# A change to a kernel

A Trainium2 kernel in raw Bass. Each change is traced through the code before it is run; then its result is given, and at the end why.

## The inputs

From the reference program:

~~~python
D_MODEL = 2048
BATCH = 1
SEQ = 256
DEPTH = 1
DEC_BATCH = 8
DEC_SEQ = 8
PAST_LEN = 1024
PAGE_SIZE = 128
HEAD_DIM = 64
RW_WIDTH = D_MODEL // 2
RW_HEADS = RW_WIDTH // HEAD_DIM
AT_WIDTH = D_MODEL - RW_WIDTH
AT_HEADS = AT_WIDTH // HEAD_DIM
MIX_WIDTH = RW_WIDTH + AT_WIDTH
DECAY_LORA = 64
ICLR_LORA = 64
GATE_LORA = 128
GN_EPS = 64e-5
IDX_HEADS = 16
IDX_DIM = 64
TOPK_MAX = 256
Q_BLOCK = 128
N_BUCKETS = 32
MAX_DISTANCE = 128
MEM_TOKENS = 256
X_HEADS = 4
X_HEAD_DIM = 128
X_WIDTH = X_HEADS * X_HEAD_DIM
N_GROUPS = 4
EXPERTS_PER_GROUP = 8
N_EXPERTS = N_GROUPS * EXPERTS_PER_GROUP
TOP_K_EXPERT = 2
D_EXPERT = 512
MOE_BLOCK = 64
NORM_EPS = 1e-6
RW_SPLITS = [RW_WIDTH, 2 * RW_WIDTH, 3 * RW_WIDTH, 3 * RW_WIDTH + DECAY_LORA, 3 * RW_WIDTH + DECAY_LORA + ICLR_LORA]
RW_PROJ = 3 * RW_WIDTH + DECAY_LORA + ICLR_LORA + GATE_LORA
AT_PROJ = 3 * AT_WIDTH + IDX_HEADS * IDX_DIM + IDX_DIM + IDX_HEADS
PROJ_WIDTH = RW_PROJ + AT_PROJ
~~~

The reference program's inputs, by name, type and shape:

~~~text
x_prompt: float32 [1, 256, 2048]
x_sample: float32 [8, 8, 2048]
mem_prompt: float32 [1, 256, 2048]
cache_k: float32 [1, 80, 128, 16, 64]
cache_v: float32 [1, 80, 128, 16, 64]
cache_idx_k: float32 [1, 80, 128, 64]
page_table: int32 [8, 8]
state_wkv: float32 [1, 8, 16, 64, 64]
state_shift: float32 [1, 8, 3328]
cache_mem_k: float32 [1, 8, 256, 4, 128]
cache_mem_v: float32 [1, 8, 256, 4, 128]
g_mix: float32 [1, 2048]
w_in: float32 [1, 2048, 7504]
mu_shift: float32 [1, 3328]
rw_w0: float32 [1, 1024]
rw_w2: float32 [1, 64, 1024]
rw_a0: float32 [1, 1024]
rw_a2: float32 [1, 64, 1024]
rw_g2: float32 [1, 128, 1024]
rw_kk: float32 [1, 1024]
rw_ka: float32 [1, 1024]
rw_rk: float32 [1, 16, 64]
rw_ln_g: float32 [1, 1024]
rw_ln_b: float32 [1, 1024]
w_out: float32 [1, 2048, 2048]
g_cross: float32 [1, 2048]
g_mem: float32 [1, 2048]
w_cq: float32 [1, 2048, 512]
w_ck: float32 [1, 2048, 512]
w_cv: float32 [1, 2048, 512]
w_co: float32 [1, 512, 2048]
g_ffn: float32 [1, 2048]
w_rg: float32 [1, 2048, 4]
b_rg: float32 [1, 4]
w_re: float32 [1, 2048, 32]
b_re: float32 [1, 32]
w_e1: float32 [1, 32, 2048, 512]
w_e3: float32 [1, 32, 2048, 512]
w_e2: float32 [1, 32, 512, 2048]
rel_bias: float32 [32, 16]
g_final: float32 [2048]
~~~

## The kernel

This version passes the check below. Parts that the changes do not touch are left out, as marked.

~~~python
import math
from contextlib import ExitStack
import numpy as np
import concourse.bass as bass
from concourse import mybir
F32 = mybir.dt.float32
I32 = mybir.dt.int32
ALU = mybir.AluOpType
ACT = mybir.ActivationFunctionType
AXX = mybir.AxisListType.X
P = 128
D = 2048
KT = D // P
SP_, SS = 256, 64
TOK = SP_ + SS
DB, T = 8, 8
TILES = [(0, 128), (128, 128), (256, 64)]
HD = 64
NH = 16
HP = NH // 2
RWT = 26
# ... lines 22 to 27 left out
CP, CS = 32, 8
PAST, PAGE, NPG = 1024, 128, 8
KEYS = PAST + SS
NEG = -1.0e30
XW, XH, MEM = 512, 4, 256
NE, NG, EPG, DE = 32, 4, 8, 512
# ... lines 34 to 37 left out
TOPK_P, TOPK_S = 64, 256
# ... lines 39 to 47 left out
def consts():
# ... lines 49 to 78 left out
    cns = np.where((bq[:, None] // T == bq[None, :] // T) & (bq[None, :] % T <= bq[:, None] % T), 0, NEG)
    hq = np.arange(P)
    rep = np.stack([(bq[:, None] // T == b) & (bq[:, None] % T == hq[None, :] % T) for b in range(DB)], 1)
    reph = np.zeros((P, P))
    reph[64:80] = np.arange(NH)[:, None] == hq[None, :] // T
    dqq = hq[:, None] % T == bq[None, :] % T
    at, parts = 0, []
    for n, a in [("cn", cn), ("cns", pad(cns)), ("rep", pad(rep)), ("reph", reph), ("dqq", dqq), ("iota", p[:, None])]:
# ... lines 87 to 98 left out
    dist = np.maximum(PAST + T - 1 - np.arange(REV), 0)
# ... lines 100 to 106 left out
def cdw(cd, n):
    return cd[:, CW[n][0]:CW[n][0] + CW[n][1]]
# ... lines 109 to 112 left out
def build(nc, I, O, C):
    st = ExitStack()
    with st:
        def keep(name, shape, dt=F32):
            return st.enter_context(nc.sbuf_tensor(name, shape, dt))
        sems = Semaphores(nc, st)
        sem, pool_dma_sem = sems.new, sems.of_pool_dma
        bank = [st.enter_context(nc.psum_tensor(f"bank{i}", [P, 512], F32)) for i in range(8)]
# ... lines 121 to 123 left out
        pcol = lambda n: prm[:, PRM[n][0] // P, PRM[n][0] % P:PRM[n][0] % P + PRM[n][1]]
        fr = keep("fr", [P, RWT, TOK])
        x1 = keep("x1", [P, 3, D])
        xf = x1[:, :, :].rearrange("p t d -> p (t d)")
        ph = (nc, pool_dma_sem, sem, bank, cm, cw, pcol, prm, fr, sems.retire)
        rev_d = nc.dram_tensor("rev_d", (NH, REV), F32, kind="Internal").ap()
# ... lines 130 to 147 stand in the diff
                         iqs=view(wf, 10880, DB, HP, 2, T), wts=view(wf, 11904, 576), nm=view(wf, 12480, 2, SP_))
                S["ki"] = fr[:, 13:, :].rearrange("p n c -> p (n c)")[:, 0:DB * NPG * HD].rearrange("p (b n d) -> p b n d", b=DB, n=NPG)
                pj = Projection(sems, bank, wproj, S["ht"], S["fa"], fr, I["w_in"][0].rearrange("(kt p) n -> p kt n", p=P))
                project(ph, I, C, pj, rev_d, tp_d, bs_d, S)
# ... lines 152 to 160 stand in the diff
                R = {"t": [al(f"t{i}", [P, HP, TOK])[:, :, :] for i in range(1, 7)] + [al("ar", [P, 2, HP, TOK])], **A}
                R["al"] = al
                rwkv_prepare(ph, I, O, C, mkv_d, R)
                sems.next_stage()
                rwkv_core(ph, I, O, ao_d, R)
                sems.next_stage()
                rwkv_finish(ph, I, O, C, R)
                sems.next_stage()
            with ExitStack() as tmp:
                al = lambda n, s, d=F32: tmp.enter_context(nc.sbuf_tensor(n, s, d))
                S = {"mk": al("mk", [P, 2, XW]), "mv": al("mv", [P, 2, XW]), "mkt": al("mkt", [P, XH, MEM]), "qt": al("qt", [P, XH, TOK]),
                     "ckk": al("ckk", [P, 4, 2, XW]), **A}
                mix_out(ph, I, O, mkv_d, S)
                sems.next_stage()
                cross(ph, I, O, S)
                sems.next_stage()
        with ExitStack() as tmp:
            al = lambda n, s, d=F32: tmp.enter_context(nc.sbuf_tensor(n, s, d))
            S = {"x1": x1, "hn": al("hn", [P, 3, D]), "cmo": al("cmo", [P, CONSTS["c_moe"].shape[1]]), "c_moe": C["c_moe"],
                 "gates": al("gates", [P, 3, NE]), "slot": al("slot", [P, 3, NE]), "rounds": al("rounds", [P, 1], I32),
                 "gx": al("gx", [P, KT]), "w": al("wexp", [P, RING, 2, 4 * DE]), "s_w": [sems.lasting(f"wexp_in{i}") for i in range(RING)]}
            route(ph, I, S)
            sems.next_stage()
            experts(ph, I, S)
            sems.next_stage()
            finish(ph, I, O, S)
class Semaphores:
# ... lines 188 to 194 left out
    def lasting(self, name):
        return self.kept.enter_context(self.nc.semaphore(name))
# ... lines 197 to 213 left out
def norm_to_features(ph, tag, x, sizes, gain, ht, wait_x, tb, scratch, out=None, by_row=False):
    nc, pool_dma_sem, sem, bank, cm, cw, pcol, prm, fr, retire = ph
# ... lines 216 to 228 left out
    def dve(v):
# ... lines 230 to 240 left out
        for t, m in enumerate(sizes):
            for q in range(KT // 4):
# ... lines 243 to 245 left out
                v.tensor_tensor(ht[:, 4 * q:4 * q + 4, 128 * t:128 * t + m],
                                bank[tb[q % 2]][:, 0:4 * m].rearrange("p (a m) -> p a m", a=4),
                                gain[:, 4 * q:4 * q + 4].unsqueeze(2).to_broadcast([P, 4, m]), ALU.mult).then_inc(tpr, 1)
# ... lines 249 to 264 left out
class Projection:
    def __init__(self, sems, bank, w, ht, fa, fr, win):
        self.bank, self.w, self.ht, self.win = bank, w, ht, win
        self.s_w = [sems.lasting("win0_in"), sems.lasting("win1_in")]
        self.made, self.taken = sems.lasting("f_made"), sems.lasting("f_taken")
# ... lines 270 to 310 left out
def project(ph, I, C, pj, rev_d, tp_d, bs_d, S):
    nc, pool_dma_sem, sem, bank, cm, cw, pcol, prm, fr, retire = ph
    ht, ss, cd, pti, ki, ci = S["ht"], S["ss"], S["cd"], S["pti"], S["ki"], I["cache_idx_k"][0]
# ... lines 314 to 317 left out
        al = lambda n, s, d=F32: tmp.enter_context(nc.sbuf_tensor(n, s, d))
# ... lines 319 to 340 left out
    with nc.Block() as block:
        @block.sync
        def _(sp):
            for t, (t0, m) in enumerate(TILES):
                src = I["x_prompt"][0] if t < 2 else I["x_sample"].rearrange("b t d -> (b t) d")
                sp.dma_start(x[:m, t, :], src[t0 % SP_:t0 % SP_ + m, :]).then_inc(s_x[t], 16)
                if t == 0:
                    sp.dma_start(cm[:, :], C["c_main"]).then_inc(s_c, 16)
# ... lines 349 to 353 left out
            sp.dma_start(bk, C["c_bkt"]).then_inc(s_bk, 16)
            sp.dma_start(rb[:, :], I["rel_bias"]).then_inc(s_bk, 16)
            sp.dma_start(cd[:, :], C["c_dsa"]).then_inc(s_cd, 16)
            sp.dma_start(pti[:, :], I["page_table"].rearrange("b n -> (b n)").unsqueeze(0)).then_inc(s_pt, 16)
            sp.wait_ge(s_pt, 16)
            for c in range(4):
                for i in range(NPG * DB // 4 * c, NPG * DB // 4 * (c + 1)):
                    load_page(sp, I, pti, ki[:, i // NPG, i % NPG, :], ci, i).then_inc(s_ki, 16)
# ... lines 362 to 366 left out
            sp.wait_ge(s_ki, 16 * NPG * DB)
# ... lines 368 to 373 left out
        def _(a):
            load_params(a, by_act, s_prin[1])
            act_n(a)
            for i in range(3):
                pj.take(a, i + 1)
                a.wait_ge(rv_made, i + 1)
                a.activation(rv[:, 512 * i:512 * i + 512], bank[5][:NH, :], ACT.Copy).then_inc(rv_read, 1)
            pj.take(a, K0)
        @block.vector
        def _(v):
# ... lines 384 to 389 left out
            v.tensor_copy(ss[:, :, :], bank[4][:, 0:208].rearrange("p (b c) -> p b c", b=DB)).then_inc(ss_done, 1)
        @block.tensor
        def _(e):
# ... lines 393 to 402 left out
            for i in range(3):
# ... lines 404 to 408 left out
                e.matmul(bank[5][:NH, :], rb[:, :], bk[:, 512 * i:512 * i + 512], start=True, stop=True).then_inc(rv_made, 1)
# ... lines 410 to 416 left out
def load_recurrent_constants(sp, I, C, S):
    wf, s_lora = S["wf"], S["s_lora"]
    sp.dma_start(view(wf, LORA["w2a2"], NH * HD, rows=64), I["rw_w2"][0]).then_inc(s_lora, 16)
    sp.dma_start(wf[64:P, LORA["w2a2"]:LORA["w2a2"] + NH * HD], I["rw_a2"][0]).then_inc(s_lora, 16)
    sp.dma_start(view(wf, LORA["heads"], CONSTS["c_heads"].shape[1]), C["c_heads"]).then_inc(s_lora, 16)
    sp.dma_start(view(wf, MEMX, 2, D), I["mem_prompt"][0].rearrange("(t p) d -> p t d", p=P)).then_inc(S["s_memx"], 16)
    sp.dma_start(view(wf, LORA["g2"], NH * HD), I["rw_g2"][0]).then_inc(s_lora, 16)
def load_memory_weights(sp, I, S, c):
    dst = view((S["wf"], S["xf"])[c % 2], MEMW[c % 2], KT, PCH)
    src = I[("w_ck", "w_cv")[c // 2]][0].rearrange("(kt p) n -> p kt n", p=P)[:, :, PCH * (c % 2):PCH * (c % 2) + PCH]
    sp.dma_start(dst, src).then_inc(S["s_wm"][c % 2], 16)
def rwkv_prepare(ph, I, O, C, mkv_d, R):
    nc, pool_dma_sem, sem, bank, cm, cw, pcol, prm, fr, retire = ph
    t1, t2, t3, t4, t5, t6, ar = R["t"]
    wf, s_lora, s_memx, s_wm = R["wf"], R["s_lora"], R["s_memx"], R["s_wm"]
    with ExitStack() as tmp:
        al = lambda n, s, d=F32: tmp.enter_context(nc.sbuf_tensor(n, s, d))
# ... lines 434 to 452 left out
    with nc.Block() as block:
        @block.sync
        def _(sp):
# ... lines 456 to 459 left out
            for i, n in enumerate(("mk_p", "mv_p")):
                sp.wait_ge(mem_taken, 4 * i + 4)
                sp.dma_start(mkv_d[i], mkv[:, i, :, :]).then_inc(s_mkv, 16)
                for t in range(2):
                    sp.dma_start(O[n][0, 0].rearrange("s h d -> s (h d)")[P * t:P * t + P, :], mkv[:, i, t, :]).then_inc(s_mkv, 16)
            retire(sp)
        @block.vector
        def _(v):
# ... lines 468 to 479 left out
            v.wait_ge(nb_read, HP)
# ... lines 481 to 507 left out
        def _(a):
# ... lines 509 to 527 left out
            a.activation(nr[:, :], bank[4][0:NH, 0:TOK], ACT.Sqrt).then_inc(nr_root, 1)
# ... lines 529 to 554 left out
        def _(e):
            at = [0]
            def memory(count):
                for _ in range(count):
                    g, k = divmod(at[0], KT)
                    c, t = divmod(g, 2)
                    if k == 0:
                        e.wait_ge(s_wm[c % 2], 16 * (c // 2 + 1))
# ... lines 563 to 568 left out
            e.wait_ge(s_memx, 16)
# ... lines 570 to 576 left out
            e.wait_ge(s_lora, 64)
# ... lines 578 to 612 left out
def rwkv_core(ph, I, O, ao_d, R):
    nc, pool_dma_sem, sem, bank, cm, cw, pcol, prm, fr, retire = ph
# ... lines 615 to 618 left out
        al = lambda n, s, d=F32: tmp.enter_context(nc.sbuf_tensor(n, s, d))
# ... lines 620 to 689 left out
    with nc.Block() as block:
        @block.sync
        def _(sp):
# ... lines 693 to 702 left out
            sp.dma_start(fr[:, 8:16, :], ao_d).then_inc(R["s_ao"], 16)
# ... lines 704 to 707 left out
        def _(g):
# ... lines 709 to 719 left out
            for k, f0, gi, hg, ti, t0, m, q, hp in quads():
# ... lines 721 to 733 left out
                for dst, col in ((bx, 1), (vx, 3)):
                    for p_ in range(2):
                        g.tensor_tensor(dst[:, p_, 0:E, :], tm[:, p_, col, :].unsqueeze(1).to_broadcast([P, E, P]), em, ALU.mult).then_inc(bv_spread, 1)
# ... lines 737 to 788 left out
        def _(v):
# ... lines 790 to 794 left out
            def chain(gi, place):
                for part, cg, c in parts(gi, place):
                    hg, ti = GROUPS[cg]
                    t0, _ = TILES[ti]
                    C = CP if ti < 2 else CS
# ... lines 800 to 825 left out
                    v.tensor_tensor(yt[:, 4 * hg:4 * hg + 4, t0 + C * c:t0 + C * (c + 1)],
                                    bank[CHB][:, 0:4 * C].rearrange("p (a t) -> p a t", a=4),
                                    qys[:, buf, 1, :, C * c:C * (c + 1)], ALU.add).then_inc(y_read, 1)
                    n["ready"] += 1
                    v.wait_ge(st_ready, n["ready"])
            for k, f0, gi, hg, ti, t0, m, q, hp in quads():
                two = cw("ab16" if ti < 2 else "ab8").rearrange("s (a t) -> s a t", a=2)
                low = cw("lo16" if ti < 2 else "lo8")
                for i in range(2 if ti == 2 else 0):
                    v.wait_ge(ab_made, 6 * k + 2 * i + 2)
                    v.tensor_tensor((ab, ak)[i][:, :, :, 0:m], bank[2 + 2 * i][:, :].rearrange("s (h a t) -> s h a t", h=4, a=2),
                                    two.unsqueeze(1).to_broadcast([P, 4, 2, m]), ALU.mult).then_inc(ab_read, 2)
                if ti == 2:
                    v.wait_ge(ab_made, 6 * k + 6)
                    v.tensor_tensor(a1[:, :, 0:m], bank[6][:, 0:4 * m].rearrange("s (h t) -> s h t", h=4),
                                    low.unsqueeze(1).to_broadcast([P, 4, m]), ALU.mult).then_inc(ab_read, 2)
                for i in range(4 if ti < 2 else 0):
                    v.wait_ge(ab_made, 6 * k + i + 1)
                    dst = (ab, ak)[i // 2]
                    v.tensor_tensor(dst[:, i % 2::2, :, 0:SS],
                                    bank[2 + i][:, 0:4 * SS].rearrange("s (h a t) -> s h a t", h=2, a=2),
                                    two.unsqueeze(1).to_broadcast([P, 2, 2, SS]), ALU.mult).then_inc(ab_read, 1)
                for i in range(2 if ti < 2 else 0):
                    v.wait_ge(ab_made, 6 * k + 5 + i)
                    v.tensor_tensor(a1[:, i::2, 0:SS], bank[(6, 1)[i]][:, 0:2 * SS].rearrange("s (h t) -> s h t", h=2),
                                    low.unsqueeze(1).to_broadcast([P, 2, SS]), ALU.mult).then_inc(ab_read, 1)
# ... lines 852 to 869 left out
                for h in range(4):
                    v.tensor_tensor(wx[:, h, 0:ne, :], xx[:, h, HD:P].unsqueeze(1).to_broadcast([P, ne, HD]), em, ALU.mult).then_inc(w_spread, 1)
# ... lines 872 to 897 left out
        def _(e):
            n = {"step": 0, "ready": 0, "load": 0, "export": 0}
            half = lambda z, h: z[HD * (h % 2):HD * (h % 2) + HD]
            def chain(gi, place):
                for part, cg, c in parts(gi, place):
                    hg, ti = GROUPS[cg]
                    C = CP if ti < 2 else CS
# ... lines 905 to 943 left out
            for k, f0, gi, hg, ti, t0, m, q, hp in quads():
# ... lines 945 to 1002 left out
                for it in range(nit):
# ... lines 1004 to 1007 left out
                    lo = (lambda h: a1[:, h, 0:SS]) if it == 0 else (lambda h: pw[:, (it - 1) % 2, 1, h, 0:SS])
# ... lines 1009 to 1109 left out
def rwkv_finish(ph, I, O, C, R):
    nc, pool_dma_sem, sem, bank, cm, cw, pcol, prm, fr, retire = ph
# ... lines 1112 to 1120 left out
    with nc.Block() as block:
        @block.sync
        def _(sp):
            sp.dma_start(heads[:, :], C["c_heads"]).then_inc(s_c, 16)
# ... lines 1125 to 1161 left out
        def _(a):
# ... lines 1163 to 1167 left out
            a.activation(nr[:, :], bank[4][0:NH, 0:TOK], ACT.Sqrt, scale=1.0 / HD, bias=epsb[0:NH, 0:1]).then_inc(s_read, 1)
# ... lines 1169 to 1185 left out
def dsa_select(ph, I, O, pj, rev_d, tp_d, bs_d, S):
    nc, pool_dma_sem, sem, bank, cm, cw, pcol, prm, fr, retire = ph
    fa, ik2, vtp, vts, ikw, nm, cd, iqs, wts, ki, nms = [S[n] for n in ("fa", "ik2", "vtp", "vts", "ikw", "nm", "cd", "iqs", "wts", "ki", "nms")]
# ... lines 1189 to 1193 left out
    with ExitStack() as tmp:
        al = lambda n, s, d=F32: tmp.enter_context(nc.sbuf_tensor(n, s, d))
        m8 = al("m8", [P, 8])
        need = al("need", [P, 1])
        cum = al("cum", [P, KEYS])
        one = al("one", [P, 1])
    rl, acc, rln, wsc = view(S["xf"], 4096, 2, SP_), view(S["xf"], 4608, 2, SP_), view(S["xf"], 5120, DB, SS), view(S["xf"], 5872, 2, NH)
    sc, turns = view(S["wf"], 12992, KEYS, rows=SS), view(S["wf"], 14080, 2, KEYS)
# ... lines 1202 to 1215 left out
    with nc.Block() as block:
        @block.sync
        def _(sp):
# ... lines 1219 to 1225 left out
            sp.dma_start(tp_d, bass.AP(rev_d.tensor, PAST + T - 1 - P, [[REV, NH], [-1, P], [1, 3 * P]])).then_inc(s_rv, 16)
            sp.dma_start(bs_d[:, :, 0:PAST], bass.AP(rev_d.tensor, T - 1, [[REV, NH], [-1, T], [1, PAST]])).then_inc(s_rv, 16)
            for b in range(DB):
                sp.dma_start(bs_d[:, :, PAST + T * b:PAST + T * b + T], bass.AP(rev_d.tensor, L, [[REV, NH], [-1, T], [1, T]])).then_inc(s_rv, 16)
# ... lines 1230 to 1241 left out
        def _(g):
            for b in range(DB):
                if b >= 2:
                    g.wait_ge(kit_made, 2 * (b - 1))
                g.tensor_copy(kd[:, b % 2, :, :, :], ki[:, b, :, :].unsqueeze(2).to_broadcast([P, NPG, 2, HD])).then_inc(kd_done, 1)
        @block.tensor
        def _(e):
            for t, (t0, m) in enumerate(TILES):
                e.transpose(bank[t][:m, 0:80], fa[:80, 32, t0:t0 + m], cw("ident")[:80, :80]).then_inc(ikw_made, 1)
            e.matmul(bank[5][:, 0:SS], cdw(cd, "reph")[64:80, :], fa[64:80, 32, SP_:], start=True, stop=True).then_inc(wt_made, 1)
# ... lines 1252 to 1308 left out
        def _(a):
# ... lines 1310 to 1329 left out
            for b in range(DB):
                for i, (c0, c1) in enumerate(cols):
# ... lines 1332 to 1334 left out
                    a.activation(srl[:, c0:c1], bank[2 + i][:, :], ACT.Relu).then_inc(srelu_done, 1)
# ... lines 1336 to 1351 left out
        def _(v):
            d = chain_of(v, dch)
            d(v.memset(one[:, :], 1.0))
# ... lines 1355 to 1357 left out
            d(v.tensor_scalar(wsc[:, :, :], ikw[:, 0:2, HD:HD + NH], IDXW, None, ALU.mult))
# ... lines 1359 to 1364 left out
            for n in range(NH):
                accumulate(n)
            d(v.memset(iqs[:, :, :, :, :], 0.0))
            for p_ in range(2):
                r = slice(HD * p_, HD * p_ + HD)
                ins = v.tensor_copy(iqs[r, :, :, p_, :], fa[r, 24:32, SP_:].rearrange("p h (b q) -> p b h q", q=T))
# ... lines 1371 to 1374 left out
            v.tensor_tensor(wts[:, :].rearrange("p (b x) -> p b x", x=72)[:, :, 0:T], bank[5][:, 0:SS].rearrange("p (b q) -> p b q", q=T),
                            cdw(cd, "dqq").rearrange("p (b q) -> p b q", q=T), ALU.mult).then_inc(wts_ready, 1)
            for n in range(NH, 2 * NH):
                accumulate(n)
            for qt in range(2):
                nk = P * (qt + 1)
                cn = cdw(cd, "cn")[:, SP_ * qt:SP_ * qt + nk]
                scp = acc[:, qt, 0:nk]
                d(v.tensor_tensor(scp, scp, cn, ALU.add))
                for r in range(top_turns(TOPK_P)):
                    top_turn(v, d, r, scp, turns, m8, TOPK_P, nk, P)
                top_mask(v, d, scp, m8, turns[:, 0, 0:nk], turns[:, 1, 0:nk], cum[:, 0:nk], one[:, 0:1].to_broadcast([P, nk]), need, TOPK_P, nm[:, qt, 0:nk], P)
                d(v.tensor_tensor(nm[:, qt, 0:nk], nm[:, qt, 0:nk], cn, ALU.min))
            v.wait_ge(new_made, 1)
            v.scalar_tensor_tensor(sc[:, PAST:], bank[4][:SS, 0:SS], IDXW, cdw(cd, "cns")[0:SS, :], ALU.mult, ALU.add).then_inc(sc_read, 1)
            v.wait_ge(sc_made, DB)
            for i, (c0, c1) in enumerate(cols):
                v.tensor_scalar(sc[:, c0:c1], bank[5 + i][:SS, :], IDXW, None, ALU.mult).then_inc(sc_read, 1)
# ... lines 1393 to 1400 stand in the diff
    src = sc if r == 0 else wk[:rows, (r - 1) % 2, 0:nk]
    d(v.max(m8[:rows, :], src))
    if r < top_turns(topk) - 1:
        d(v.match_replace(wk[:rows, r % 2, 0:nk], m8[:rows, :], src, NEG * 3))
def top_mask(v, d, sc, m8, gt, eq, cum, ones, need, topk, out, rows):
    last = (topk - 1) % 8
    least = m8[:rows, last:last + 1]
    d(v.tensor_scalar(gt, sc, least, None, ALU.is_gt))
    d(v.tensor_scalar(eq, sc, least, None, ALU.is_equal))
    d(v.tensor_reduce(need[:rows, :], gt, AXX, ALU.add))
    d(v.tensor_scalar(need[:rows, :], need[:rows, :], -1.0, float(topk), ALU.mult, ALU.add))
    d(v.tensor_tensor_scan(cum, ones, eq, 0.0, ALU.mult, ALU.add))
    d(v.scalar_tensor_tensor(eq, cum, need[:rows, :], eq, ALU.is_le, ALU.mult))
# ... lines 1414 to 1420 stand in the diff
        al = lambda n, s, d=F32: tmp.enter_context(nc.sbuf_tensor(n, s, d))
        sm = al("sm", [P, 3, 2, 2])
    bp, lg, pt = view(S["wf"], 12992, 2, 2, SP_), view(S["wf"], 14016, 2, 2, SP_), view(S["wf"], 15040, 2, 4, P)
    s_bp = [sem("bias_in0"), sem("bias_in1")]
    bm_done, qk_made, lg_done, mx_done, ex_done, rc_done = [sem("p_" + n) for n in ("bm", "qk", "logits", "max", "exp", "recip")]
    nrm, pt_made, pt_read, o_made, o_read, qkn_done = [sem("p_" + n) for n in ("norm", "turned", "taken", "o", "o_read", "sample_qk_kept")]
    units = [(qt, hp) for qt in range(2) for hp in range(HP)]
    fill = (FILL_PROMPT - FILL_PROMPT0) // len(units) // 2
    def normalize(g, n):
        nk = P * (units[n][0] + 1)
        g.wait_ge(rc_done, n + 1)
        g.tensor_tensor(lg[:, n % 2, :, 0:nk], lg[:, n % 2, :, 0:nk], sm[:, 2, n % 2, :].unsqueeze(2).to_broadcast([P, 2, nk]), ALU.mult).then_inc(nrm, 1)
    def take(a, n):
        qt, hp = units[n]
        a.wait_ge(pt_made, n + 1)
        a.activation(pt[:, n % 2, :, :].rearrange("p (h j) q -> p h j q", h=2)[:, :, 0:qt + 1, :],
                     bank[4][:, :].rearrange("p (h j q) -> p h j q", h=2, j=2)[:, :, 0:qt + 1, :], ACT.Copy).then_inc(pt_read, 1)
        a.wait_ge(o_made, n + 1)
        a.activation(ao[:, hp, P * qt:P * qt + P], bank[6][:, 0:P], ACT.Copy).then_inc(o_read, 1)
# ... lines 1440 to 1445 stand in the diff
                if n >= 2:
                    sp.wait_ge(lg_done, 2 * (n - 1))
                src = tp_d[2 * hp:2 * hp + 2, :, P * (1 - qt):P * (1 - qt) + nk].rearrange("h p s -> p h s")
# ... lines 1449 to 1454 stand in the diff
        @block.gpsimd
        def _(g):
            for n, (qt, hp) in enumerate(units):
                nk = P * (qt + 1)
                g.wait_ge(s_bp[n % 2], 16 * (n // 2 + 1))
                g.tensor_tensor(bp[:, n % 2, :, 0:nk], bp[:, n % 2, :, 0:nk], nm[:, qt, 0:nk].unsqueeze(1).to_broadcast([P, 2, nk]), ALU.add).then_inc(bm_done, 1)
# ... lines 1461 to 1464 left out
        def _(e):
            def qk(n):
                qt, hp = units[n]
                nk = P * (qt + 1)
                if n >= 2:
                    e.wait_ge(lg_done, 2 * (n - 1))
# ... lines 1471 to 1475 left out
            for n, (qt, hp) in enumerate(units):
# ... lines 1477 to 1482 left out
                for p_ in range(2):
                    for j in range(qt + 1):
                        ins = e.transpose(bank[4][:, (2 * p_ + j) * P:(2 * p_ + j + 1) * P], lg[:, n % 2, p_, j * P:(j + 1) * P], cw("ident"))
# ... lines 1486 to 1496 left out
        def _(a):
            for n, (qt, hp) in enumerate(units):
                nk = P * (qt + 1)
                a.wait_ge(mx_done, n + 1)
                for p_ in range(2):
                    a.activation(lg[:, n % 2, p_, 0:nk], lg[:, n % 2, p_, 0:nk], ACT.Exp, bias=sm[:, 0, n % 2, p_:p_ + 1],
# ... lines 1503 to 1509 left out
        def _(v):
            for n, (qt, hp) in enumerate(units):
                nk = P * (qt + 1)
                v.wait_ge(bm_done, n + 1)
                if n >= 2:
                    v.wait_ge(pt_made, n - 1)
                for p_ in range(2):
                    v.wait_ge(qk_made, 2 * n + p_ + 1)
                    v.scalar_tensor_tensor(lg[:, n % 2, p_, 0:nk], bank[2 * (n % 2) + p_][:, 0:nk], HD ** -0.5, bp[:, n % 2, p_, 0:nk],
                                           ALU.mult, ALU.add).then_inc(lg_done, 1)
                v.wait_ge(lg_done, 2 * n + 2)
                v.tensor_reduce(sm[:, 0, n % 2, :], lg[:, n % 2, :, 0:nk], AXX, ALU.max, negate=True).then_inc(mx_done, 1)
                if n == 1:
                    v.tensor_copy(S["qn"][:, :, :], fa[:, 0:8, SP_:]).then_inc(qkn_done, 1)
# ... lines 1524 to 1534 stand in the diff
    with ExitStack() as tmp:
        al = lambda n, s, d=F32: tmp.enter_context(nc.sbuf_tensor(n, s, d))
        qs = al("qs", [P, 1152])
        diff = al("diff", [P, 2, TOK])
        sm = al("ssm", [P, 4])
    wf = S["wf"]
    vp, kp, ktr = view(S["xf"], 0, VPN, AT), view(wf, 0, NPG, AT), view(wf, 8192, HP, 512)
    pt, bs, lg, om = view(wf, 12288, 9, P), view(wf, 13440, KEYS), view(wf, 14528, KEYS), view(wf, 15616, 2 * P)
# ... lines 1543 to 1548 stand in the diff
    s_k = [sem(f"k_pages_in{i}") for i in range(2)]
    s_v = [pool_dma_sem(f"v_pages_in{i}") for i in range(VPN // 2)]
    ck = I["cache_k"][0].rearrange("n p h d -> n p (h d)")
    cv = I["cache_v"][0].rearrange("n p h d -> n p (h d)")
    cols = KEY_COLS[0:2]
    ktr_made, ktr_read, qs_ready, qk_grp, new_made, new_kept = [sem("a_" + n) for n in ("k_turned", "k_taken", "q_spread", "qk_group", "new_logits", "new_kept")]
    lg_done, mx_done, ex_done, rc_done, nrm = [sem("a_" + n) for n in ("logits", "max", "exp", "recip", "norm")]
# ... lines 1556 to 1567 left out
    with nc.Block() as block:
        @block.sync
        def _(sp):
            def keys(b):
                for i in range(2):
                    if b:
                        sp.wait_ge(ktr_made, 16 * (b - 1) + 8 * i + 8)
                    for n in range(4):
                        load_page(sp, I, pti, kp[:, 4 * i + n, :], ck, NPG * b + 4 * i + n).then_inc(s_k[i], 16)
                    if b:
                        pj.load(sp, pj.free_chunks(tiles_by(at_turns(b - 1) + 8 * i + 7)))
            keys(0)
# ... lines 1580 to 1585 stand in the diff
            sp.wait_ge(ktr_made, 16 * DB)
            load_recurrent_constants(sp, I, C, S)
            sp.wait_ge(qk_grp, 4 * DB)
            load_memory_weights(sp, I, S, 0)
            sp.wait_ge(sho_sb, 3)
            sp.dma_start(O["shift_p"][0, 0].rearrange("(c p) -> c p", p=P), shw[0:26, 0, :]).then_inc(s_sho, 16)
            dst = O["shift_s"][0].rearrange("b (c p) -> (b c) p", p=P)
            for g in range(2):
                sp.dma_start(dst[104 * g:104 * g + 104, :], shw[:, 1 + g, :]).then_inc(s_sho, 16)
            sp.wait_ge(o_read, 4 * DB)
            sp.dma_start(ao_d[:, :, SP_:], ao[:, :, :]).then_inc(s_ao, 16)
            retire(sp)
            sp.wait_ge(s_ao, 16)
# ... lines 1599 to 1606 stand in the diff
                    load_page(g, I, pti, vp[:, 2 * (m % (VPN // 2)) + n, :], cv, 2 * m + n).then_inc(s_v[m % (VPN // 2)], 16)
        @block.tensor
        def _(e):
            def new_logits(b):
# ... lines 1611 to 1617 stand in the diff
                ins.then_inc(new_made, 1)
# ... lines 1619 to 1633 stand in the diff
                    i, y = divmod(turn, 8)
                    g = 16 * b + turn
                    hp = HPS[y]
                    if y == 0:
                        e.wait_ge(s_k[i], 64 * (b + 1))
                    if g >= 2:
# ... lines 1640 to 1649 left out
            for b in range(DB):
# ... lines 1651 to 1656 left out
                for c in range(3):
                    if 3 * b + c >= 1:
                        e.wait_ge(pt_read, 3 * b + c)
                    for n in range(4 * c, min(4 * c + 4, 9)):
                        w = P if n < 8 else SS
                        ins = e.transpose(bank[5][:w, (n % 4) * P:(n % 4 + 1) * P], lg[:, n * P:n * P + w], cw("ident"))
# ... lines 1663 to 1691 left out
        def _(a):
# ... lines 1693 to 1699 left out
            def exponent(b):
                a.wait_ge(mx_done, b + 1)
                a.activation(lg[:, :], lg[:, :], ACT.Exp, bias=sm[:, 0:1], accum_out=sm[:, 1:2]).then_inc(ex_done, 1)
            take_keys(0)
            exponent(0)
            for b in range(DB):
# ... lines 1706 to 1716 left out
                for p_ in range(2):
                    for c in range(2):
                        r = slice(HD * p_, HD * p_ + HD)
                        a.activation(ao[r, c:8:2, T * b:T * b + T],
                                     bank[7][r, (2 + c) * P:(3 + c) * P].rearrange("p (j x q) -> p j x q", x=4, q=T)[:, :, 2 * c + p_, :], ACT.Copy).then_inc(o_read, 1)
# ... lines 1722 to 1728 left out
        def _(v):
            def spread(b):
                if b:
                    v.wait_ge(qk_grp, 4 * b)
                for p_ in range(2):
                    r = slice(HD * p_, HD * p_ + HD)
                    v.tensor_copy(qs[r, :].rearrange("p (h x) -> p h x", x=144)[:, :, T * p_:T * p_ + T], qn[r, :, T * b:T * b + T]).then_inc(qs_ready, 1)
            def keep_new(b):
                v.wait_ge(new_made, b + 1)
                v.scalar_tensor_tensor(lgn[:, :], bank[5][:, 0:SS], HD ** -0.5, bs[:, PAST:], ALU.mult, ALU.add).then_inc(new_kept, 1)
            d = chain_of(v, shift_ch)
            def shift(g):
                c0, n = 2 * g, 2
                v.wait_ge(pj.taken, ATT + c0 + n)
                v.tensor_copy(sho[:, :, c0:c0 + n], fr[:, c0:c0 + n, SP_ - 1:TOK:8].rearrange("p c i -> p i c")).then_inc(sho_ready, 1)
                f, dd = fr[:, c0:c0 + n, :], diff[:, 0:n, :]
                fs_, ds = f[:, :, SP_:].rearrange("p c (b t) -> p c b t", t=T), dd[:, :, SP_:].rearrange("p c (b t) -> p c b t", t=T)
                v.tensor_tensor(dd[:, :, 1:SP_], f[:, :, 0:SP_ - 1], f[:, :, 1:SP_], ALU.subtract)
                v.tensor_scalar(dd[:, :, 0], f[:, :, 0], -1.0, None, ALU.mult)
                v.tensor_tensor(ds[:, :, :, 1:T], fs_[:, :, :, 0:T - 1], fs_[:, :, :, 1:T], ALU.subtract)
                d(v.tensor_tensor(ds[:, :, :, 0], ss[:, :, c0:c0 + n].rearrange("p b c -> p c b"), fs_[:, :, :, 0], ALU.subtract))
                d(v.tensor_tensor(dd, dd, pcol("mu_shift")[:, c0:c0 + n].unsqueeze(2).to_broadcast([P, n, TOK]), ALU.mult))
                v.wait_ge(sho_ready, g + 1)
                d(v.tensor_tensor(f, f, dd, ALU.add))
            v.memset(qs[:, :], 0.0).then_inc(qs_zero, 1)
            v.wait_ge(qs_zero, 1)
            spread(0)
            v.wait_ge(s_bs, 16)
            keep_new(0)
# ... lines 1758 to 1766 stand in the diff
                v.tensor_copy(lg[:, PAST:], lgn[:, :]).then_inc(lg_done, 1)
                v.wait_ge(lg_done, 3 * b + 3)
                v.tensor_reduce(sm[:, 0:1], lg[:, :], AXX, ALU.max, negate=True).then_inc(mx_done, 1)
                if b + 1 < DB:
                    keep_new(b + 1)
# ... lines 1772 to 1774 left out
                v.tensor_scalar(lg[:, :], lg[:, :], sm[:, 2:3], None, ALU.mult).then_inc(nrm, 1)
                for g in SHIFTS.get(b, ()):
                    shift(g)
def mix_out(ph, I, O, mkv_d, S):
    nc, pool_dma_sem, sem, bank, cm, cw, pcol, prm, fr, retire = ph
    x1, mk, mv, mkt, qt_, ckk = S["x1"], S["mk"], S["mv"], S["mkt"], S["qt"], S["ckk"]
    with ExitStack() as tmp:
        al = lambda n, s, d=F32: tmp.enter_context(nc.sbuf_tensor(n, s, d))
# ... lines 1783 to 1794 left out
    with nc.Block() as block:
# ... lines 1796 to 1826 left out
        def _(v):
            v.memset(eps, EPS).then_inc(n_eps, 1)
            v.wait_ge(S["s_x1"], 48)
            def keep(t):
                m = TILES[t][1]
                for q in range(KT // 4):
                    v.wait_ge(n_turned, 4 * t + q + 1)
                    v.tensor_tensor(ht[:, 4 * q:4 * q + 4, P * t:P * t + m], bank[4 + q % 3][:, 0:4 * m].rearrange("p (a m) -> p a m", a=4),
                                    pcol("g_cross")[:, 4 * q:4 * q + 4].unsqueeze(2).to_broadcast([P, 4, m]), ALU.mult).then_inc(n_kept, 1)
# ... lines 1836 to 1904 left out
def cross(ph, I, O, S):
    nc, pool_dma_sem, sem, bank, cm, cw, pcol, prm, fr, retire = ph
    x1, mk, mv, mkt, qt_, ckk = S["x1"], S["mk"], S["mv"], S["mkt"], S["qt"], S["ckk"]
    cvv, wco = view(S["wf"], 8192, 4, 2, XW), view(S["wf"], 0, XH, D)
    with ExitStack() as tmp:
        al = lambda n, s, d=F32: tmp.enter_context(nc.sbuf_tensor(n, s, d))
# ... lines 1911 to 1913 left out
        lg = al("clg", [P, 4, 4, MEM])
# ... lines 1915 to 1917 left out
    qk_made, lg_done, mx_done, ex_done, rc_done, nrm = [sem("c_" + n) for n in ("qk", "logits", "max", "exp", "recip", "norm")]
# ... lines 1919 to 1927 left out
    with nc.Block() as block:
# ... lines 1929 to 1935 left out
        def _(a):
            for b in range(4):
                a.dma_start(cvv[:, b, :, :], cvd[b]).then_inc(s_v, 16)
            def exponent(n):
                a.wait_ge(mx_done, n + 1)
                for j in range(nh(UN[n])):
                    a.activation(lg[:, n, j, :], lg[:, n, j, :], ACT.Exp, bias=sm[:, n, 0, j:j + 1], accum_out=sm[:, n, 1, j:j + 1]).then_inc(ex_done, 1)
# ... lines 1943 to 1976 left out
        def _(e):
# ... lines 1978 to 1983 left out
            def sample_logits(n):
                e.wait_ge(lg_done, n)
# ... lines 1986 to 2057 left out
        def _(v):
            v.memset(qx[:, :, :], 0.0).then_inc(qx_zero, 1)
            v.wait_ge(qx_zero, 1)
            for b in range(DB):
                v.tensor_copy(qx[:, b, :].rearrange("p (h x) -> p h x", x=40)[:, :, 0:T], qt_[:, :, SP_ + T * b:SP_ + T * b + T]).then_inc(qx_ready, 1)
            def softmax(n):
                u = UN[n]
                if u[0] == "p":
# ... lines 2066 to 2068 left out
                    ins.then_inc(lg_done, 1)
                else:
                    v.wait_ge(qk_made, 4 + 4 * (u[1] + 1))
                    v.tensor_scalar(lg[:, n, 0, :], bank[LGB[n][0]][:, 0:MEM], P ** -0.5, None, ALU.mult).then_inc(lg_done, 1)
                v.wait_ge(lg_done, n + 1)
                w = nh(u)
                v.tensor_reduce(sm[:, n, 0, 0:w], lg[:, n, 0:w, :], AXX, ALU.max, negate=True).then_inc(mx_done, 1)
# ... lines 2076 to 2078 left out
                v.tensor_tensor(lg[:, n, 0:w, :], lg[:, n, 0:w, :], sm[:, n, 2, 0:w].unsqueeze(2).to_broadcast([P, w, MEM]), ALU.mult).then_inc(nrm, 1)
# ... lines 2080 to 2093 left out
def route(ph, I, S):
    nc, pool_dma_sem, sem, bank, cm, cw, pcol, prm, fr, retire = ph
    x1, hn, cmo, gates, slot, rounds = S["x1"], S["hn"], S["cmo"], S["gates"], S["slot"], S["rounds"]
    with ExitStack() as tmp:
        al = lambda n, s, d=F32: tmp.enter_context(nc.sbuf_tensor(n, s, d))
# ... lines 2099 to 2101 left out
        lo = al("rlog", [P, 3, NG + NE])
# ... lines 2103 to 2107 left out
        m8 = al("rm8", [P, 3, 8])
        gt = al("rgt", [P, 3, NE])
        eq = al("req", [P, 3, NE])
        cum = al("rcum", [P, 3, NE])
        ex = al("rex", [P, 3, NE])
        ws = al("rws", [P, 3])
        need = al("rneed", [P, 1])
# ... lines 2115 to 2124 left out
    with nc.Block() as block:
# ... lines 2126 to 2165 left out
        def _(v):
# ... lines 2167 to 2189 left out
            v.tensor_tensor(ex[:, :, :], el, m8[:, :, 0:1].to_broadcast([P, 3, NE]), ALU.subtract).then_inc(subs, 1)
# ... lines 2191 to 2210 left out
def load_expert_unit(sp, I, S, p, u, ahead=0):
# ... lines 2212 to 2229 left out
def experts(ph, I, S):
    nc, pool_dma_sem, sem, bank, cm, cw, pcol, prm, fr, retire = ph
# ... lines 2232 to 2236 left out
        al = lambda n, z: tmp.enter_context(nc.sbuf_tensor(n, z, F32))
# ... lines 2238 to 2254 left out
    with nc.Block() as block:
# ... lines 2256 to 2285 left out
        def _(v):
            mine = lambda z, q: z[:, :, bass.DynSlice(4 * q, 4)].unsqueeze(3).to_broadcast([P, 3, 4, SLOTS])
            cut = lambda z: z.rearrange("p t (e s) -> p t e s", e=4)
            def onehots(r, q):
                v.tensor_tensor(cut(oh), cmw(cmo, "iota_slots").unsqueeze(1).unsqueeze(1).to_broadcast([P, 3, 4, SLOTS]), mine(slot, q), ALU.is_equal).then_inc(oh_ready, 1)
                v.wait_ge(oh_ready, r * QUADS + (q + 1))
            def take_rows(r, q, buf, h):
                for i in range(4):
                    v.wait_ge(xg_made, (r * QUADS + q) * 8 + (4 * h + i + 1))
                    k = first_k(h, i)
                    v.tensor_tensor(xg[buf][:, k:k + 3:2, :], bank[GB[i // 2][i % 2]][:, :].rearrange("p (k s) -> p k s", k=2),
                                    S["gx"][:, k:k + 3:2].unsqueeze(2).to_broadcast([P, 2, QS]), ALU.mult).then_inc(xg_read, 1)
# ... lines 2298 to 2436 left out
def finish(ph, I, O, S):
    nc, pool_dma_sem, sem, bank, cm, cw, pcol, prm, fr, retire = ph
    x1 = S["x1"]
    with ExitStack() as tmp:
        al = lambda n, s, d=F32: tmp.enter_context(nc.sbuf_tensor(n, s, d))
# ... lines 2442 to 2449 left out
    with nc.Block() as block:
        @block.sync
        def _(sp):
# ... lines 2453 to 2455 left out
            for t in range(2):
                sp.wait_ge(fo, t + 1)
                sp.dma_start(O["y_p"][0, P * t:P * t + P, :], x1[:, t, :]).then_inc(s_o, 16)
# ... lines 2459 to 2517 left out
~~~

## The check

Each version is built for the chip and then run in the instruction-level simulator with its race detector on. The run must end, and the outputs must be finite and agree with the reference within bounds. A version can fail by a data race, a semaphore race, a deadlock, NaN or inf, wrong values, a read of memory that it has not written, or a refusal by the build. The simulator fills memory that was never written with NaN and refuses most reads of bytes that still belong to an earlier tile.

## Change 1, to the kernel above

~~~diff
--- before.py
+++ after.py
@@ -130,18 +130,19 @@
         tp_d = nc.dram_tensor("tp_d", (NH, P, 3 * P), F32, kind="Internal").ap()
         bs_d = nc.dram_tensor("bs_d", (NH, T, KEYS), F32, kind="Internal").ap()
         ao_d = nc.dram_tensor("ao_d", (P, HP, TOK), F32, kind="Internal").ap()
+        nm_d = nc.dram_tensor("nm_d", (SS, PAST), F32, kind="Internal").ap()
         mkv_d = nc.dram_tensor("mkv_d", (2, P, 2, XW), F32, kind="Internal").ap()
         with ExitStack() as work_scope:
             work = work_scope.enter_context(nc.sbuf_tensor("work", [P, 16384], F32))
             wf = work[:, :]
             A = {"xf": xf, "wf": wf, "x1": x1, "s_rv": sems.lasting("bias_rows_out"), "s_aop": sems.lasting("prompt_attention_out"),
-                 "s_lora": sems.lasting("lora_in"), "s_memx": sems.lasting("mem_in"), "s_wm": [sems.lasting(f"wmem{i}_in") for i in range(2)],
+                 "s_nm": sems.lasting("sample_mask_out"), "s_bm": sems.lasting("sample_mask_in"), "s_lora": sems.lasting("lora_in"), "s_memx": sems.lasting("mem_in"), "s_wm": [sems.lasting(f"wmem{i}_in") for i in range(2)],
                  "s_wlow": [sems.lasting(f"wmix{i}_low_in") for i in range(2)], "s_whigh": [sems.lasting(f"wmix{i}_high_in") for i in range(2)],
                  "s_x1": sems.lasting("x1_in"), "s_ao": sems.lasting("attention_in"), "s_mkv": sems.lasting("mem_out"), "s_so": [sems.of_pool_dma(f"so_out{i}") for i in range(2)], "s_wco": sems.lasting("wco_in"), "s_ck": [sems.lasting(f"ckk_in{i}") for i in range(4)]}
             with ExitStack() as tmp:
                 al = lambda n, s, d=F32: tmp.enter_context(nc.sbuf_tensor(n, s, d))
                 S = {"vts": al("vts", [SS, AT]), "cd": al("cd", [P, CONSTS["c_dsa"].shape[1]]), "qn": al("qn", [P, HP, SS]), "kn": al("kn", [P, HP, SS]),
-                     "pti": al("pti", [1, DB * NPG], I32), "nms": al("nms", [SS, KEYS]), "aos": al("aos", [P, HP, SS]), "ss": al("ss", [P, DB, RWT]), **A}
+                     "pti": al("pti", [1, DB * NPG], I32), "nms": al("nms", [P, KEYS]), "aos": al("aos", [P, HP, SS]), "ss": al("ss", [P, DB, RWT]), **A}
                 S["ht"] = al("ht", [P, KT, TOK])
                 wproj = al("w", [P, 2, KT, PCH])
                 S.update(vtp=view(xf, 0, 2, AT), aop=view(xf, 2048, HP, SP_), ikw=view(xf, 5632, 3, 80), fa=view(wf, 0, ATT, TOK), ik2=view(wf, 10560, TOK),
@@ -152,9 +153,9 @@
                 sems.next_stage()
                 dsa_select(ph, I, O, pj, rev_d, tp_d, bs_d, S)
                 sems.next_stage()
-                dsa_prompt(ph, I, O, pj, tp_d, ao_d, S)
+                dsa_prompt(ph, I, O, pj, tp_d, ao_d, nm_d, S)
                 sems.next_stage()
-                sample_attention(ph, I, O, C, pj, bs_d, ao_d, S)
+                sample_attention(ph, I, O, C, pj, bs_d, nm_d, ao_d, S)
                 sems.next_stage()
             with ExitStack() as tmp:
                 al = lambda n, s, d=F32: tmp.enter_context(nc.sbuf_tensor(n, s, d))
@@ -1393,8 +1394,8 @@
             v.wait_ge(sc_read, 3)
             for r in range(top_turns(TOPK_S)):
                 top_turn(v, d, r, sc[:, :], turns, m8, TOPK_S, KEYS, SS)
-            top_mask(v, d, sc[:, :], m8, turns[0:SS, 0, :], turns[0:SS, 1, :], cum[0:SS, :], one[0:SS, 0:1].to_broadcast([SS, KEYS]), need, TOPK_S, nms[:, :], SS)
-            d(v.tensor_tensor(nms[:, PAST:], nms[:, PAST:], cdw(cd, "cns")[0:SS, :], ALU.min))
+            top_mask(v, d, sc[:, :], m8, turns[0:SS, 0, :], turns[0:SS, 1, :], cum[0:SS, :], one[0:SS, 0:1].to_broadcast([SS, KEYS]), need, TOPK_S, nms[0:SS, :], SS)
+            d(v.tensor_tensor(nms[0:SS, PAST:], nms[0:SS, PAST:], cdw(cd, "cns")[0:SS, :], ALU.min))
 def top_turns(topk):
     return -(-topk // 8)
 def top_turn(v, d, r, sc, wk, m8, topk, nk, rows):
@@ -1414,7 +1415,7 @@
     d(v.tensor_tensor(gt, gt, eq, ALU.add))
     if out is not None:
         d(v.tensor_scalar(out, gt, -1.0, -NEG, ALU.add, ALU.mult))
-def dsa_prompt(ph, I, O, pj, tp_d, ao_d, S):
+def dsa_prompt(ph, I, O, pj, tp_d, ao_d, nm_d, S):
     nc, pool_dma_sem, sem, bank, cm, cw, pcol, prm, fr, retire = ph
     fa, vt, nm, ao = S["fa"], S["vtp"], S["nm"], S["aop"]
     with ExitStack() as tmp:
@@ -1440,6 +1441,7 @@
     with nc.Block() as block:
         @block.sync
         def _(sp):
+            sp.dma_start(nm_d, S["nms"][0:SS, 0:PAST]).then_inc(S["s_nm"], 16)
             sp.wait_ge(S["s_rv"], 16 * (3 + DB))
             for n, (qt, hp) in enumerate(units):
                 nk = P * (qt + 1)
@@ -1449,6 +1451,8 @@
                 sp.dma_start(bp[:, n % 2, :, 0:nk], src).then_inc(s_bp[n % 2], 16)
                 pj.load(sp, pj.free_chunks(ATT + (FILL_PROMPT0 + 2 * max(0, n - 1) * fill) // KT))
             pj.load(sp, pj.free_chunks(ATT + FILL_PROMPT // KT))
+            sp.wait_ge(S["s_nm"], 16)
+            load_masks(sp, nm_d, S, 0)
             sp.wait_ge(o_read, len(units))
             sp.dma_start(ao_d[:, :, 0:SP_], ao[:, :, :]).then_inc(S["s_aop"], 16)
             retire(sp)
@@ -1524,11 +1528,13 @@
                     v.tensor_copy(S["kn"][:, :, :], fa[:, 8:16, SP_:]).then_inc(qkn_done, 1)
                 v.wait_ge(ex_done, 2 * n + 2)
                 v.reciprocal(sm[:, 2, n % 2, :], sm[:, 1, n % 2, :]).then_inc(rc_done, 1)
+def load_masks(sp, nm_d, S, b):
+    sp.dma_start(S["nms"][:, 0:PAST], bass.AP(nm_d.tensor, PAST * T * b, [[0, NH], [PAST, T], [1, PAST]])).then_inc(S["s_bm"], 16)
 def load_page(sp, I, pti, dst, src, i):
     page = sp.value_load(pti[0:1, i:i + 1], min_val=0, max_val=I["cache_k"].shape[1] - 1)
     return sp.dma_start(dst, src[bass.DynSlice(page, 1), :, :].squeeze(0))
 KEY_COLS = [(0, 512), (512, 1024), (1024, KEYS)]
-def sample_attention(ph, I, O, C, pj, bs_d, ao_d, S):
+def sample_attention(ph, I, O, C, pj, bs_d, nm_d, ao_d, S):
     nc, pool_dma_sem, sem, bank, cm, cw, pcol, prm, fr, retire = ph
     vts, cd, qn, kn, pti, nms, ao, ss = [S[n] for n in ("vts", "cd", "qn", "kn", "pti", "nms", "aos", "ss")]
     VPN = 6
@@ -1543,6 +1549,7 @@
     sho, lgn = view(wf, 15872, 9, RWT), view(wf, 16128, SS)
     shw = cd[0:104, 0:3 * P].rearrange("p (g c) -> p g c", g=3)
     s_bs, s_ao, qs_zero = sem("sample_bias_in"), sem("attention_out"), sem("a_q_zero")
+    bm, s_bm, bm_done = nms[:, 0:PAST], S["s_bm"], sem("a_bias_masked")
     sho_ready, sho_turned, sho_sb, s_sho, shift_ch = [sem(n) for n in (
         "shift_rows_ready", "shift_rows_turned", "shift_rows_copied", "shift_rows_out", "shift_chain")]
     SHG = [(0, 26), (26, 104), (130, 104)]
@@ -1580,6 +1587,9 @@
             sp.dma_start(bs[:, :], bs_d.rearrange("h q s -> (h q) s")).then_inc(s_bs, 16)
             keys(1)
             for b in range(DB):
+                if b + 1 < DB:
+                    sp.wait_ge(lg_done, 3 * b + 3)
+                    load_masks(sp, nm_d, S, b + 1)
                 if b + 2 < DB:
                     keys(b + 2)
                 pj.load(sp, pj.free_chunks(tiles_by(at_p(b) + 3 * FILL_P + FILL_O)))
@@ -1599,8 +1609,17 @@
             sp.wait_ge(s_sho, 48)
         @block.gpsimd
         def _(g):
+            def add_bias(b):
+                if b == 0:
+                    g.wait_ge(s_bs, 16)
+                g.wait_ge(s_bm, 16 * (b + 1))
+                g.tensor_tensor(bm, bm, bs[:, 0:PAST], ALU.add).then_inc(bm_done, 1)
             g.wait_ge(S["s_aop"], 16)
             for m in range(DB * NPG // 2):
+                if m == 3:
+                    add_bias(0)
+                if m % 4 == 3 and m // 4 + 1 < DB:
+                    add_bias(m // 4 + 1)
                 if m >= VPN // 2:
                     g.wait_ge(o_pair, m - VPN // 2 + 1)
                 for n in range(2):
@@ -1611,7 +1630,7 @@
                 e.wait_ge(qs_ready, 2 * b + 2)
                 if b:
                     e.wait_ge(new_kept, b)
-                e.matmul(bank[5][:, 0:SS], cdw(cd, "rep")[0:SS, P * b:P * b + P], nms[:, PAST:], start=True, stop=False)
+                e.matmul(bank[5][:, 0:SS], cdw(cd, "rep")[0:SS, P * b:P * b + P], nms[0:SS, PAST:], start=True, stop=False)
                 for y, hp in enumerate(HPS):
                     j = 32 * (y % 4)
                     ins = e.matmul(bank[5][j:j + 32, 0:SS], qs[:, hp * P + j:hp * P + j + 32], kn[:, hp, :], start=False, stop=(y >= 4))
@@ -1619,15 +1638,13 @@
             def logits(b):
                 def group(x):
                     i, lo = divmod(x, 2)
-                    if lo == 0:
-                        if b:
-                            e.wait_ge(lg_done, 3 * (b - 1) + i + 1)
-                        e.matmul(bank[2 + i][:, :], cdw(cd, "rep")[0:SS, P * b:P * b + P], nms[:, 512 * i:512 * i + 512], start=True, stop=False)
+                    if lo == 0 and b:
+                        e.wait_ge(lg_done, 3 * (b - 1) + i + 1)
                     e.wait_ge(ktr_read, 16 * b + 4 * x + 4)
                     for y in range(4):
                         hp, j = HPS[4 * lo + y], slice(32 * y, 32 * y + 32)
                         ins = e.matmul(bank[2 + i][j, :], qs[:, hp * P + 32 * y:hp * P + 32 * y + 32], ktr[:, 4 * lo + y, :],
-                                       start=False, stop=(lo == 1))
+                                       start=(lo == 0), stop=(lo == 1))
                     ins.then_inc(qk_grp, 1)
                 new_logits(b)
                 for turn in range(16):
@@ -1758,9 +1775,10 @@
             for b in range(DB):
                 if b:
                     v.wait_ge(pt_made, 3 * b)
+                v.wait_ge(bm_done, b + 1)
                 for i, (c0, c1) in enumerate(cols):
                     v.wait_ge(qk_grp, 4 * b + 2 * i + 2)
-                    v.scalar_tensor_tensor(lg[:, c0:c1], bank[2 + i][:, :], HD ** -0.5, bs[:, c0:c1], ALU.mult, ALU.add).then_inc(lg_done, 1)
+                    v.scalar_tensor_tensor(lg[:, c0:c1], bank[2 + i][:, :], HD ** -0.5, bm[:, c0:c1], ALU.mult, ALU.add).then_inc(lg_done, 1)
                 if b + 1 < DB:
                     spread(b + 1)
                 v.wait_ge(new_kept, b + 1)
~~~

### Trace

1. The hunks in diff order.
 - `build`: new DRAM `nm_d` (64, 1024), lasting semaphores `s_nm` and `s_bm`, `nms` grown from 64 to 128 partitions, `nm_d` passed to two stages.
 - `dsa_select`: `nms[:, ...]` becomes `nms[0:SS, ...]`.
 - `dsa_prompt`: SP stores `nms[0:SS, 0:PAST]` to `nm_d` first, later waits `s_nm` and calls `load_masks(..., 0)`.
 - `load_masks`: DMA into all 128 partitions of `nms[:, 0:PAST]`, `s_bm` +16.
 - `sample_attention`: `bm` view and `bm_done`; SP reloads masks per batch; GpSimd adds `bs` into `bm`; PE's mask matmul on banks 2 and 3 goes, with `start` moved to `lo == 0`; VectorE adds `bm` instead of `bs`.

2. Space. `nms` keeps KEYS = 1088 fp32 per partition, 4352 bytes. Fewer partitions already reserved those bytes on all 128, so nothing grows. `nm_d` is in DRAM.

3. Who writes rows 64–127 of `nms`? In `dsa_select` only rows 0–63 are written. The store takes `nms[0:SS, 0:PAST]`, written by `top_mask`'s last `tensor_scalar`; the chained `min` on `PAST:` follows that. It is issued in the next stage's block. `load_masks` then writes all 128 rows of columns 0–1023. The surviving PE read is `nms[0:SS, PAST:]`, rows 0–63 of columns 1024–1087, which no load touches. No unwritten byte is read.

4. Is the round trip through DRAM ordered? The Trainium skill's DMA page says two DMAs on one queue are not ordered and the full semaphore count must be waited for. `sp.wait_ge(S["s_nm"], 16)` stands before `load_masks(sp, nm_d, S, 0)`. It covers both the read of `nm_d` and the overwrite of `nms`, since the store has finished reading it. Closed by that wait.

5. The load's addresses. The source is offset 1024·8·b with `[[0, 16], [1024, 8], [1, 1024]]`: 131072 elements against the destination's 128 × 1024. In order, partition p = 8h + q gets mask row 8b + q. For b = 7 the last row is 63, inside `nm_d`. The removed matmul used `rep`, which selects `bq // T == b` and `bq % T == hq % T`: the same row. `bs` is loaded as `(h q) s`, the same partition order. The source is 3-D and the destination 2-D with equal counts; other visible DMAs match their ranks. No printed line shows whether the builder minds, so this remains a small residual risk.

6. Values. The mask is 0 or -1e30 from `(gt - 1) * 1e30`. Formerly the matmul put it in PSUM before the factor 1/8; now it is added whole after the factor. Both leave zero after the exponent, and a selected key gets exactly `bs`. In fp32 -1e30 plus a bias stays finite.

7. PSUM flags. Without the mask matmul, who clears banks 2 and 3? For `lo = 0`, y = 0..3 write partitions 32y to 32y+31 with `start=True`. On trn2 the first matmul clears bits over the bank times the quadrants written, by the skill's PSUM page, so four starts clear four separate quadrants. `lo = 1` adds to the same quadrants without start. `qs` has its nonzero columns for hp at 16·hp within the 128, and the stationary slice is 32 wide, so `lo = 0` writes every one of the 32 rows. No partial sum is lost, and all 128 rows are written.

8. Waits that went with the removed block: `lg_done` at `3 * (b - 1) + i + 1` is kept under `lo == 0 and b`. For b = 1, i = 1 it is 2, after VectorE read bank 3. The bank reuse remains guarded.

9. Mask reuse. Batch 0: GpSimd waits `s_bs` 16 and `s_bm` 16, adds in place, `bm_done` = 1. VectorE waits 1, reads columns 0–511 and 512–1023, then copies the new logits: `lg_done` = 3. SP waits 3 and loads mask 1: `s_bm` = 32. Batch 3: `s_bm` 64, `bm_done` 4, `lg_done` 12, then mask 4. Last: `s_bm` 128, `bm_done` 8, no further load. One load is in flight at a time, so 16(b+1) cannot be met by another load. GpSimd's write precedes the reload through `bm_done`, VectorE and `lg_done`. No race remains here.

10. Do the added waits deadlock? GpSimd has 32 trips; at m = 3 it does `add_bias(0)` and `add_bias(1)` before loading V pair 3. `add_bias(1)` needs `lg_done` 3: batch 0's logits, needing K pages and `bm_done` 1 but no V. SP reaches its wait after `keys(1)`, which needs `ktr_made` 16, batch 0's key turns. That proceeds.
 Middle, m = 15: `add_bias(4)` needs `lg_done` 12, so logits of batch 3, `bm_done` 4 (given at m = 11) and `pt_made` 9, batch 2's transposes. All V pairs below 15 are issued, covering batches 0–2 whole, so even outputs of batch 2 ahead on PE would not be blocked. V pair 14 waits `o_pair` 12, batch 2's outputs, which need no bias of batch 4.
 Last, m = 27 gives `add_bias(7)`; at m = 31 the test `8 < DB` is false.

11. SP in the loop. At iteration b it waits `lg_done` 3b+3 before `keys(b + 2)`. K pages for b were issued at iteration b-2 or earlier, and projection chunks freed by `at_p(b - 1)` at the end of iteration b-1. `lg_done` 3b+3 needs also `new_kept` b+1 from VectorE's previous turn and `spread(b + 1)` on `qk_grp` 4b+4, whose increments belong to batch b. `keys(b + 2)` itself waits on batch b+1's turns, which need nothing SP has yet to load behind the new wait, beyond K pages already issued. PE's exact queue between is left out, but it has no printed dependence on a later mask. No cycle follows.

12. Operands: GpSimd's `tensor_tensor` has SBUF inputs and output only, [128, 1024], all starting at partition 0, same-position in place. `bs` is filled once and `load_recurrent_constants` follows `ktr_made` 128; VectorE read `bs` past that point before, and `add_bias(7)` is ordered ahead of the last logits. Where `LORA` lies is left out, but `keep_new(7)` aside, the reads only moved earlier relative to logits.

13. Weighing: no fault is established. The riskiest access is the reload of `nms[:, 0:PAST]` under VectorE's reads, closed by `sp.wait_ge(lg_done, 3 * b + 3)`. The rank mismatch of the load and the unseen PE order leave some doubt. The forecast is that it passes.

Verdict before the run: it passes the check (chance of passing: 83 in 100).

### Result

The version passed the check. It also gave the right result on a Trainium2 chip.

## Why change 1 passed

A near version deadlocked:

~~~text
DeadlockException: Deadlock detected!
simulate(): machine quiescent with 7 timeline(s) still parked — deadlock:
  Core 0: DVE waits for PL, PL waits for PE, PE waits for DVE.
  The program has branches, so an instruction said to be still to come may never run.
  Core 0: DVE is stuck at I-7722 (EventSemaphore, just before kernel.py:1781): a_bias_masked (Sem192) is 0 and must be >= 1. PL I-4657 (TensorTensor, kernel.py:1616) would add 1, but comes 1 instruction after I-4656, where PL is stuck; 7 more instructions would add to it.
[cut]
~~~

From that version to this one:

~~~diff
--- before.py
+++ after.py
@@ -1617,10 +1617,10 @@
             g.wait_ge(S["s_aop"], 16)
             for m in range(DB * NPG // 2):
-                if m >= VPN // 2:
-                    g.wait_ge(o_pair, m - VPN // 2 + 1)
                 if m == 3:
                     add_bias(0)
                 if m % 4 == 3 and m // 4 + 1 < DB:
                     add_bias(m // 4 + 1)
+                if m >= VPN // 2:
+                    g.wait_ge(o_pair, m - VPN // 2 + 1)
                 for n in range(2):
                     load_page(g, I, pti, vp[:, 2 * (m % (VPN // 2)) + n, :], cv, 2 * m + n).then_inc(s_v[m % (VPN // 2)], 16)
~~~

The easiest place to break it is the order inside GpSimd's loop. VectorE now stops at `v.wait_ge(bm_done, b + 1)` before it forms a batch's logits, and only `add_bias` raises `bm_done`. GpSimd takes its instructions in order and also waits on `o_pair`, which by its name and counts follows the outputs made from each pair of V pages; its increments are in the left-out lines.

Here `add_bias(0)` stands before `g.wait_ge(o_pair, m - VPN // 2 + 1)`. At m = 3 the mask is added first, with only `s_bs` 16 and `s_bm` 16 needed, and neither needs an output of batch 0. Then the wait for `o_pair` 1 can be met: logits, softmax and outputs can follow.

The near version had those two pieces swapped. GpSimd was stuck at I-4656, printed as one instruction before the TensorTensor I-4657. The message does not name its semaphore, but of the waits ahead of that first add, `s_aop`, `s_bs` and `s_bm` are raised by SP's DMAs, which leaves `o_pair` at m = 3 as the wait on PE. `a_bias_masked` was 0 and VectorE needed 1. The message gives the ring: DVE waits for PL, PL for PE, PE for DVE. Its "7 more instructions" are the other seven of eight `add_bias` calls.

The later calls keep the same lead: at m = 7, `add_bias(2)` comes ahead of the wait for `o_pair` 5. The rule, that a wait must not stand ahead of the increment it depends on in one queue, comes from the code and the message.

The trace in hindsight. The forecast was right. Step 10 decided it: it ran `add_bias(0)` and `add_bias(1)` at m = 3 ahead of V pair 3 and found no dependence on a V page. It did not name the `o_pair` 1 wait at m = 3, the one that closes the ring when it comes first; step 13 instead named the mask reload as the riskiest access, which step 9 had closed by `lg_done`. Steps 10 and 11 rested on left-out PE lines, and step 12 on the unprinted `LORA` offsets. The pass settles the doubt about the load's differing ranks for this build, and the correct chip result supports it there; it also shows that the left-out PE order closes no cycle in the simulator.

To carry over. When a producer step is added to a queue that already waits on a downstream result, check that for the first trip the new increment stands ahead of that wait, by following the result back to the new semaphore.
